# A change to a kernel

A Trainium2 kernel in raw Bass. Each change is traced through the code before it is run; then its result is given, and at the end why.

## The inputs

From the reference program:

~~~python
D_MODEL = 1024
BATCH = 1
SEQ = 256
DEPTH = 2
A_HEADS = 8
A_HEAD_DIM = 64
A_ROT_DIM = A_HEAD_DIM // 4
A_WIDTH = A_HEADS * A_HEAD_DIM
MOBA_BLOCK = 256
MOBA_TOPK = 3
MOBA_Q_CHUNK = 16
B_HEADS = 8
B_NOPE_DIM = 64
B_ROPE_DIM = 32
B_QK_DIM = B_NOPE_DIM + B_ROPE_DIM
B_V_DIM = 64
B_WIDTH = B_HEADS * B_V_DIM
B_Q_RANK = 384
B_KV_RANK = 256
ATTN_Q_BLOCK = 128
ROPE_THETA = 500000.0
N_BRANCH = 2
EPS = 1e-6
NEG = -1e30
D_FF = 2816
N_EXPERTS = 8
EXPERT_TOPK = 2
N_DENSE = (DEPTH + 1) // 2
N_MOE = DEPTH // 2
IN_SPLITS = (A_WIDTH, A_WIDTH, A_WIDTH, B_Q_RANK, B_KV_RANK, B_ROPE_DIM, N_BRANCH * D_MODEL)
IN_WIDTH = sum(IN_SPLITS)
SPLIT_IDX = tuple(int(v) for v in np.cumsum(IN_SPLITS)[:-1])
kernel_name = "hybrid_moba_mla_gated_moe_block"
_drawn_inputs = setup_inputs
def setup_inputs(seed: int = 0) -> dict:
    key = jax.random.key(seed)
    ks = jax.random.split(key, 24)
    f32 = jnp.float32
    def w(k, shape, fan_in):
        return jax.random.normal(k, shape, f32) * (fan_in ** -0.5)
    def g(k, shape):
        return 1.0 + 0.1 * jax.random.normal(k, shape, f32)
    return {
        "x": jax.random.normal(ks[0], (BATCH, SEQ, D_MODEL), f32),
        "attn_norm": g(ks[1], (DEPTH, D_MODEL)),
        "w_in": w(ks[2], (DEPTH, D_MODEL, IN_WIDTH), D_MODEL),
        "moba_q_norm": g(ks[3], (DEPTH, A_HEAD_DIM)),
        "moba_k_norm": g(ks[4], (DEPTH, A_HEAD_DIM)),
        "mla_cq_norm": g(ks[5], (DEPTH, B_Q_RANK)),
        "w_uq": w(ks[6], (DEPTH, B_Q_RANK, B_HEADS * B_QK_DIM), B_Q_RANK),
        "mla_ckv_norm": g(ks[7], (DEPTH, B_KV_RANK)),
        "w_ukv": w(ks[8], (DEPTH, B_KV_RANK, B_HEADS * (B_NOPE_DIM + B_V_DIM)), B_KV_RANK),
        "mla_q_norm": g(ks[9], (DEPTH, B_QK_DIM)),
        "mla_k_norm": g(ks[10], (DEPTH, B_QK_DIM)),
        "w_branch_a": w(ks[11], (DEPTH, A_WIDTH, D_MODEL), A_WIDTH),
        "w_branch_b": w(ks[12], (DEPTH, B_WIDTH, D_MODEL), B_WIDTH),
        "w_out": w(ks[13], (DEPTH, D_MODEL, D_MODEL), D_MODEL),
        "ffn_norm": g(ks[14], (DEPTH, D_MODEL)),
        "dense_w_gate_up": w(ks[15], (N_DENSE, D_MODEL, 2 * D_FF), D_MODEL),
        "dense_w_down": w(ks[16], (N_DENSE, D_FF, D_MODEL), D_FF),
        "router_w": w(ks[17], (N_MOE, D_MODEL, N_EXPERTS), D_MODEL),
        "expert_w_gate_up": w(ks[18], (N_MOE, N_EXPERTS, D_MODEL, 2 * D_FF), D_MODEL),
        "expert_w_down": w(ks[19], (N_MOE, N_EXPERTS, D_FF, D_MODEL), D_FF),
    }
def setup_inputs(seed=0):
    import zlib
    import numpy as np
    out = dict(_drawn_inputs(seed))
    spreads = {}
    factors = {}
    for name, (base, spread) in spreads.items():
        noise = np.random.default_rng([zlib.crc32(name.encode()), seed]).standard_normal(out[name].shape)
        drawn = base * np.exp(spread * noise) if base else spread * noise
        out[name] = __import__('jax').numpy.asarray(drawn.astype(out[name].dtype))
    for name, factor in factors.items():
        out[name] = (out[name] * factor).astype(out[name].dtype)
    return out
~~~

## The kernel

This version passes the check below. Parts that the changes do not touch are left out, as marked.

~~~python
import math
from contextlib import ExitStack
import numpy as np
import concourse.bass as bass
from concourse import mybir
# ... lines 6 to 11 stand in the diff
P = 128
D = 1024
T = 256
NT = T // P
DT = D // P
# ... lines 17 to 27 left out
OFF_Q, OFF_K, OFF_V, OFF_LOW = 0, WIDTH, 2 * WIDTH, 3 * WIDTH
OFF_GATE = OFF_LOW + LOW
DFF = 2816
NEXP, TOPK = 8, 2
CAP = 128
PASSES = -(-T // CAP)
ITEMS = NEXP * PASSES
FF_W = (512, 512, 512, 512, 384, 384)
FF_AT = (0, 512, 1024, 1536, 2048, 2432)
# ... lines 37 to 63 left out
U = {key[:3]: u for u, key in enumerate(UNITS)}
# ... lines 65 to 81 left out
        lo, hi = pieces(FF - 1 if p in (4, 5) else (p - 10) // 6)[p % 2]
        return (hi - lo) * D
    return 4 * FF_W[p // 6]
def loads_of(i, p):
    if isinstance(i, int) and i == 0:
        return 16 * (unit_no(0, p) // E_RAW + 1)
# ... lines 88 to 94 stand in the diff
    _at += _n
NCONST = _at
def constants():
    c = np.zeros((P, NCONST), np.float32)
    def put(name, a):
        c[:, CONST[name][0]:CONST[name][1]] = a
    i = np.arange(P)
# ... lines 102 to 109 stand in the diff
        ang = (np.arange(T, dtype=np.float32)[:, None] * inv[None, :]).astype(np.float64)
        cos, sin = np.cos(ang), np.sin(ang)
        both = lambda a, b: np.concatenate([a, b], 1).reshape(NT, P, rot).transpose(1, 0, 2).reshape(P, NT * rot)
        put(f"cos_{name}", both(cos, cos))
        put(f"sin_{name}", both(-sin, sin))
    e = np.arange(NEXP)
    put("lower8", (e[None, :] < e[:, None]).reshape(1, -1))
    put("token", i[:, None] + P * np.arange(NT)[None, :])
# ... lines 118 to 120 left out
        self.bank, self.fill, self.free, self.done = bank, fill, free, done
# ... lines 122 to 124 left out
    def use(self, bank, evacs=1, fills=1):
# ... lines 126 to 132 left out
def trunk(nc, a, out, h_rows):
# ... lines 134 to 191 left out
    tile["route"] = banks.use(0)
# ... lines 193 to 205 left out
    with ExitStack() as ctx:
        def sb(name, shape, dt=F32):
            return ctx.enter_context(nc.sbuf_tensor(name, shape, dt))
        def sem(name):
            return ctx.enter_context(nc.semaphore(name))
        def placed(name, shape, dt=F32):
            addr = -(-nc.sbuf_base // 32) * 32
            return addr, sb(name, shape, dt)
        def over(name, shape, at, dt=F32R):
            return nc.alloc_sbuf_tensor_at(name, shape, dt, offset=at)
        ps = [ctx.enter_context(nc.psum_tensor(f"ps{b}", [P, 512], F32)) for b in range(8)]
        x = sb("x_res", [P, NT, D])
        h = sb("h_scaled", [P, NT, D])
        hT_at, hT_hi = placed("hT_hi", [P, DT, T], F32R)
        hT_lo = sb("hT_lo", [P, DT, T], F32R)
        hT = [hT_hi, hT_lo]
        w_hi = [sb(f"w_hi{q}", [P, UNIT], F32R) for q in range(SPLIT)]
        w_lo = [sb(f"w_lo{q}", [P, UNIT], F32R) for q in range(SPLIT)]
        raw = [sb(f"raw{r}", [P, UNIT]) for r in range(RAW)]
        MIX_COLS = 20224
        mix_at, mix = placed("mix", [P, MIX_COLS])
        cst = sb("cst", [P, NCONST])
        gcol = sb("gcol", [P, 2 * (2 * DT + 5)])
        g_heads = sb("g_heads", [P, DEPTH, 2 * A_DIM + 2 * B_DIM])
# ... lines 230 to 235 stand in the diff
        ident = con("ident")
        ms_x, rs_x = small[:, 0:2], small[:, 2:4]
# ... lines 238 to 244 left out
        top = [0]
# ... lines 246 to 251 left out
        o_gate = part(2 * DT * T)
        gate = mix[:, o_gate:o_gate + 2 * DT * T].rearrange("p (m c) -> p m c", m=2 * DT)
# ... lines 254 to 267 left out
        yT = [over(f"yT_{n}", [P, DT, T], mix_at + 4 * o_) for n, o_ in (("hi", o_qka), ("lo", o_qkb))]
        merged = [over(f"merged_{n}", [P, DT, T], mix_at + 4 * (o_tb + DT * T * j)) for j, n in enumerate(("hi", "lo"))]
# ... lines 270 to 274 left out
        top[0] = 0
# ... lines 276 to 280 left out
        top[0] = 0
        o = part(512)
        e_act = mix[:, o:o + 512]
# ... lines 284 to 287 left out
        sel = mix[:, o:o + NT * CAP].rearrange("p (t c) -> p t c", t=NT)
        o = part(6 * (ITEMS + 2))
        route = mix[:, o:o + 6 * (ITEMS + 2)].rearrange("p (q i) -> p q i", q=6)
        o = part(12)
        stage = mix[:, o:o + 6]
        gate_next, gate_now = mix[:, o + 7:o + 8], mix[:, o + 8:o + 9]
        o = part(16 * 5)
        r16 = [mix[:, o + 16 * j:o + 16 * j + 16].rearrange("p (t e) -> p t e", t=NT) for j in range(5)]
# ... lines 296 to 316 left out
        drained = [sem(f"bank{b}_drained") for b in range(8)]
# ... lines 318 to 377 left out
        rows_added = sem("rows_added")
        route_exp = sem("route_exp")
# ... lines 380 to 385 stand in the diff
        def view(b, *shape):
            n = math.prod(shape)
            flat = ps[b][:, 0:n]
            return flat if len(shape) == 1 else flat.rearrange("p (a c) -> p a c", a=shape[0])
# ... lines 390 to 396 left out
        G0 = {"attn": 0, "ffn": DT, "cq": 2 * DT, "ckv": 2 * DT + 3}
        GN = {"attn": DT, "ffn": DT, "cq": 3, "ckv": 2}
        GL = 2 * DT + 5
# ... lines 400 to 406 left out
        def _(sp):
            def rows(ap):
                return ap.rearrange("(k p) c -> p k c", p=P)
            def source(kind, x0, x1):
                if kind == "low":
                    return 2, LOW, a["w_in"][x0, x1 * 2 * P:(x1 + 1) * 2 * P, OFF_LOW:OFF_LOW + LOW]
                if kind in ("q", "k", "v"):
                    at = {"q": OFF_Q, "k": OFF_K, "v": OFF_V}[kind]
                    return 4, WIDTH, a["w_in"][x0, x1 * 4 * P:(x1 + 1) * 4 * P, at:at + WIDTH]
# ... lines 416 to 420 left out
                if kind == "g":
                    return DT, 2 * P, a["w_in"][x0, :, OFF_GATE + 2 * P * x1:OFF_GATE + 2 * P * (x1 + 1)]
# ... lines 423 to 426 left out
                if kind == "gu":
                    at, w = FF_AT[x0] + (x1 // 2) * DFF, FF_W[x0]
                    return 4, w, a["dense_w_gate_up"][0, (x1 % 2) * 4 * P:(x1 % 2 + 1) * 4 * P, at:at + w]
# ... lines 430 to 439 left out
            def load_up(i, p, e, j, piece, first):
                w, at, half = FF_W[j], FF_AT[j] + (piece // 2) * DFF, piece % 2
# ... lines 442 to 451 left out
            def raw_free(i, p):
                n = unit_no(i, p)
                if isinstance(n, int) and n < E_RAW:
                    if n < RAW:
                        sp.wait_ge(split, NU - RAW + n + 1)
                    elif n == RAW:
                        sp.wait_ge(merged_ready, DT * DEPTH)
# ... lines 459 to 489 left out
        def _(pe):
            def fill(t):
                pe.wait_ge(drained[t.bank], t.free)
# ... lines 493 to 495 left out
            def evacuated(t):
                pe.wait_ge(drained[t.bank], t.done)
# ... lines 498 to 522 left out
            def mixer(l):
# ... lines 524 to 612 left out
                def gates(k):
# ... lines 614 to 618 left out
                    for kt in range(DT):
                        at = kt * 2 * P + (k % 2) * P
# ... lines 621 to 656 left out
                def turn_y(b):
                    for quad in range(2):
                        evacuated(tile["y", l, 2 * b + quad])
                    for j in range(2):
                        t_ = tile["yT", l, b, j]
                        start(t_)
                        for m in range(2):
                            for t in range(NT):
                                last = pe.transpose(ps[t_.bank][:, (2 * m + t) * P:(2 * m + t + 1) * P],
                                                    y[:, b, t, (2 * j + m) * P:(2 * j + m + 1) * P], ident)
                        last.then_inc(filled[t_.bank], 1)
                def branch(m, b):
# ... lines 669 to 677 left out
                    for kt in range(4):
                        at = kt * 4 * P + (m % 4) * P
                        last = three_w(ps[t_.bank][:, b * T:(b + 1) * T], u, slice(at, at + P),
# ... lines 681 to 685 left out
                def kv_up(t):
                    u = U["ukv", l, 0]
                    for half in range(2):
                        t_ = tile["ukv", l, t, half]
                        start(t_)
                        for r in range(2):
                            at = r * D + half * 512
                            last = three(ps[t_.bank][:, :], own(lowT, 3 + r, t), u, slice(at, at + 512), r == 0, r == 1)
# ... lines 694 to 711 left out
                    branch(m, 0)
                turn_y(1)
# ... lines 714 to 721 stand in the diff
                        u = U["wo", l, w]
                        if t == 0:
                            ready(u)
                        for kk in range(2):
                            kt = 2 * w + kk
                            if t == 0:
                                pe.wait_ge(merged_ready, DT * l + kt + 1)
                            for half in range(2):
# ... lines 730 to 732 left out
                                at = kk * D + half * 512
                                last = three(ps[t_.bank][:, :], own(merged, kt, t), u, slice(at, at + 512), kt == 0, kt == DT - 1)
                                if kt == DT - 1:
# ... lines 736 to 743 left out
            def turn_x(t):
                for half in range(2):
# ... lines 746 to 748 left out
                    for m in range(4):
                        kt = 4 * half + m
                        last = pe.transpose(ps[t_.bank][:, m * P:(m + 1) * P], x[:, t, kt * P:(kt + 1) * P], ident)
                    last.then_inc(filled[t_.bank], 1)
            def dense():
                def gate_up(j, p, t):
                    u, w = U["gu", j, p], FF_W[j]
                    for kk in range(4):
                        kt = 4 * (p % 2) + kk
                        last = three(ps[2 * (p // 2) + t][:, 0:w], own(hT, kt, t), u, slice(kk * w, (kk + 1) * w),
                                     kt == 0, kt == DT - 1)
                    return last
                def turn(j):
                    pe.wait_ge(d_hid_done, 2 * j + 2)
                    for t in range(NT):
                        for b in range(BLOCKS[j]):
                            last = pe.transpose(ps[(4 if j == 0 else 2) + t][:, b * P:(b + 1) * P],
                                                d_hid[:, t, b * P:(b + 1) * P], ident)
                        last.then_inc(d_turn, 1)
                def down(j, p, t, half, b):
                    lo = pieces(j)[p][0]
                    at = (b - lo) * D + half * 512
                    return three(ps[4 + 2 * t + half][:, :], own(d_hidT[j % 2], b, t), U["dn", j, p], slice(at, at + 512),
# ... lines 772 to 818 left out
            def routing():
                r_ = tile["route"]
                for t in range(NT):
# ... lines 822 to 828 left out
                    for kt in range(DT):
                        last = pe.matmul(ps[r_.bank][:, t * NEXP:(t + 1) * NEXP], xT[:, kt, t * P:(t + 1) * P],
                                         router[:, kt, :], start=kt == 0, stop=kt == DT - 1)
# ... lines 832 to 839 stand in the diff
                total = ps[n_.bank]
                pe.matmul(total[:, 0:16], before, every[:, 0:16], start=True, stop=False, skip_group_check=True)
                pe.matmul(total[:, 8:16], every, every[:, 0:8], start=False, stop=False, skip_group_check=True)
                pe.wait_ge(sel_bits, 1)
                pe.matmul(bank[:, 0:8], before, chosen[:, 0, :], start=True, stop=True, skip_group_check=True)
                pe.matmul(bank[:, 8:16], every, chosen[:, 0, :], start=True, stop=False, skip_group_check=True)
                pe.matmul(bank[:, 8:16], before, chosen[:, 1, :], start=False, stop=True, skip_group_check=True).then_inc(filled[t_.bank], 1)
                for t in range(NT):
                    cols = slice(8 * t, 8 * t + 8)
                    pe.matmul(total[:, cols], every, chosen[:, 0, :], start=False, stop=False, skip_group_check=True)
                    last = pe.matmul(total[:, cols], every, chosen[:, 1, :], start=False, stop=True, skip_group_check=True)
                last.then_inc(filled[n_.bank], 1)
# ... lines 852 to 856 left out
            def gate_up_e(i, j, first):
# ... lines 858 to 860 left out
                for piece in range(4):
# ... lines 862 to 864 left out
                    for kk in range(4):
                        kt = 4 * (piece % 2) + kk
                        last = three_e(ps[piece // 2][:, 0:w], [part_[:, kt, :] for part_ in eT], q,
                                       slice(kk * w, (kk + 1) * w), kt == 0, kt == DT - 1)
                    last.then_inc(e_used, 1)
            def down_e(i, j, first):
# ... lines 871 to 873 left out
                for piece, (lo, hi) in enumerate(pieces(j)):
                    p = dn_pos(j) + piece
                    pe.wait_ge(e_split, unit_no(i, p) + 1)
                    for b in range(lo, hi):
                        for half in range(2):
                            at = (b - lo) * D + half * 512
                            last = three_e(ps[4 + half][:, :], [part_[:, b, :] for part_ in e_hidT], split_of(p, first),
                                           slice(at, at + 512), j + b == 0, False)
                    last.then_inc(e_used, 1)
            def down_last(i):
                pe.wait_ge(e_turned, i * FF)
                for piece, (lo, hi) in enumerate(pieces(FF - 1)):
                    p = dn_pos(FF - 1) + piece
                    pe.wait_ge(e_split, unit_no(i, p) + 1)
                    for b in range(lo, hi):
                        for half in range(2):
                            at = (b - lo) * D + half * 512
                            last = three_e(ps[4 + half][:, :], [part_[:, b, :] for part_ in e_hidT], split_of(p, False),
                                           slice(at, at + 512), False, b == BLOCKS[-1] - 1)
                    last.then_inc(e_used, 1)
            def turn_e(i, j, first):
# ... lines 895 to 897 left out
                for b in range(BLOCKS[j]):
                    last = pe.transpose(ps[2][:, b * P:(b + 1) * P], e_hid[:, b * P:(b + 1) * P], ident)
                last.then_inc(turn_done, 1)
            def places(no):
                pe.wait_ge(sel_ready, no)
                for t in range(NT):
                    last = pe.matmul(ps[3][:, 0:2], sel[:, t, :], stage[:, 2 + 2 * t:4 + 2 * t], start=t == 0, stop=t == NT - 1)
                last.then_inc(meta_done, 1)
            def turn_rows(arrived_):
                pe.wait_ge(rows_in, arrived_)
                for g in range(2):
                    for m in range(4):
                        last = pe.transpose(ps[6 + g][:, m * CAP:(m + 1) * CAP], x_rows[:, (4 * g + m) * P:(4 * g + m + 1) * P],
# ... lines 911 to 917 stand in the diff
                        cols = slice((4 * g + m) * P, (4 * g + m + 1) * P)
                        for t in range(NT):
                            last = pe.matmul(ps[6 + g][:, m * CAP:(m + 1) * CAP], h[:, t, cols], sel[:, t, :], start=t == 0,
# ... lines 921 to 936 left out
            def finish_items(i):
                pe.wait_ge(e_turned, i * FF + FF)
                pe.wait_ge(e_split, i * PER_ITEM + PER_ITEM)
                for half in range(2):
                    for piece, (lo, hi) in enumerate(pieces(FF - 1)):
                        for b in range(lo, hi):
                            at = (b - lo) * D + half * 512
                            last = three_e(ps[4 + half][:, :], [part_[:, b, :] for part_ in e_hidT],
                                           split_of(piece, False), slice(at, at + 512), False, b == BLOCKS[-1] - 1)
# ... lines 946 to 948 left out
            pe.transpose(ps[7][:, 0:2 * GL], gcol_rows, ident[0:2 * GL, 0:2 * GL]).then_inc(gcol_turned, 1)
# ... lines 950 to 955 left out
            for b in range(8):
                pe.wait_ge(drained[b], bank_done[b])
# ... lines 958 to 969 left out
        def _(act):
# ... lines 971 to 977 left out
            def copy_out(dst, t_, src):
                act.copy(dst, src).then_inc(drained[t_.bank], 1)
            def hi(u):
                act.wait_ge(raw_in[u % RAW], 16 * (u // RAW + 1))
                if u >= SPLIT:
                    act.wait_ge(*unit_use(u - SPLIT))
                act.copy(w_hi[u % SPLIT][:, 0:SIZE[u]], raw[u % RAW][:, 0:SIZE[u]]).then_inc(hi_ready, 1)
            def square(n, t):
                if n == 0:
                    act.wait_ge(x_in[t], 16)
                for half in range(2) if n else ():
                    t_ = tile["dense", t, half] if n == 2 else tile["wo", n // 2, t, half]
                    act.wait_ge(drained[t_.bank], t_.done)
# ... lines 991 to 1008 left out
            def mixer(l):
                u0 = U["low", l, 0]
# ... lines 1011 to 1048 left out
                for half in range(2):
                    for t in range(NT):
                        t_ = tile["uq", l, t, half]
                        full(t_)
                        at = (2 * t + half) * n
# ... lines 1054 to 1074 left out
                hi(u0 + 16)
                act.wait_ge(kr_placed, l + 1)
                for t in range(NT):
                    for half in range(2):
                        t_ = tile["ukv", l, t, half]
                        act.wait_ge(drained[t_.bank], t_.done)
# ... lines 1081 to 1084 left out
                for k in range(16):
# ... lines 1086 to 1092 left out
                    if k % 2:
# ... lines 1094 to 1098 left out
                        copy_out(gate[:, 2 * g:2 * g + 2, :], t_, view(t_.bank, 2, T))
                        if g < 7:
                            hi(u0 + 17 + g)
# ... lines 1102 to 1109 left out
                for g in range(8):
                    t_ = tile["gate", l, g]
                    act.wait_ge(drained[t_.bank], t_.done)
                both = gate.rearrange("p (b m) c -> p b (m c)", b=2)
                for j in range(4):
                    part_ = both[:, :, j * 2 * T:(j + 1) * 2 * T]
                    act.activation(part_, part_, ACT.Sigmoid).then_inc(gate_ready, 1)
# ... lines 1117 to 1127 stand in the diff
                    t_ = tile["y", l, k // 4]
                    act.wait_ge(filled[t_.bank], t_.fill)
                else:
                    act.wait_ge(pv_done, 12 * l + k - k // 4 + 1)
            def turned_y(l, b):
                for j in range(2):
                    t_ = tile["yT", l, b, j]
                    full(t_)
                    act.copy(yT[0][:, 4 * b + 2 * j:4 * b + 2 * j + 2, :], view(t_.bank, 2, T)).then_inc(yT_hi_set, 1)
            def dense():
                def silu(j, t):
# ... lines 1139 to 1141 left out
                    act.activation(d_act[:, t, 0:FF_W[j]], ps[t][:, 0:FF_W[j]], ACT.Silu).then_inc(d_silu, 1)
                def turned_high(j):
                    for t in range(NT):
                        act.wait_ge(d_turn, 2 * j + t + 1)
                        act.copy(d_hidT[j % 2][0][:, 0:BLOCKS[j], t * P:(t + 1) * P],
                                 view((4 if j == 0 else 2) + t, BLOCKS[j], P)).then_inc(d_turned_hi, 1)
# ... lines 1148 to 1157 left out
            def turned_x(t):
                t_ = tile["xT", t, 0]
                full(t_)
                copy_out(xT[:, 0:4, t * P:(t + 1) * P], t_, view(t_.bank, 4, P))
# ... lines 1162 to 1173 left out
            at = 0
            for w, n in (("moba_q_norm", A_DIM), ("moba_k_norm", A_DIM), ("mla_q_norm", B_DIM), ("mla_k_norm", B_DIM)):
                act.dma_start(g_heads[:, :, at:at + n], a[w].partition_broadcast(P)).then_inc(heads_in, 16)
                at += n
            act.dma_start(router[:, :, :], a["router_w"][0].rearrange("(k p) e -> p k e", p=P)).then_inc(router_in, 16)
            act.wait_ge(gcol_set, 1)
# ... lines 1180 to 1187 stand in the diff
            hi(30)
            hT_high(1, 0)
# ... lines 1190 to 1209 left out
                act.wait_ge(h_gained, t + 1)
                act.dma_start(h_rows[t * P:(t + 1) * P, :], h[:, t, :]).then_inc(h_out, 16)
# ... lines 1212 to 1217 stand in the diff
                    act.wait_ge(gath_done, i * 2 + (g + 1))
                    act.copy(eT[0][:, 4 * g:4 * g + 4, :], view(6 + g, 4, CAP)).then_inc(gath_hi, 1)
            def silu_e(i, j, first):
# ... lines 1221 to 1223 left out
                act.activation(e_act[:, 0:FF_W[j]], ps[0][:, 0:FF_W[j]], ACT.Silu).then_inc(e_silu, 1)
            def turned_high_e(no, blocks):
                act.wait_ge(turn_done, no)
                act.copy(e_hidT[0][:, 0:blocks, :], view(2, blocks, CAP)).then_inc(e_turned_hi, 1)
# ... lines 1228 to 1232 left out
            def item(i, first=False):
# ... lines 1234 to 1236 left out
                for p in order:
# ... lines 1238 to 1241 left out
                    if p == 0:
                        if not first:
                            act.wait_ge(e_used, i * PER_ITEM - 4)
                        gathered(i)
# ... lines 1246 to 1271 left out
        def _(dve):
            steps = [0]
            def step(ins):
                steps[0] += 1
                ins.then_inc(dve_step, 1)
                dve.wait_ge(dve_step, steps[0])
            def full(t_):
                dve.wait_ge(filled[t_.bank], t_.fill)
            def lo(u):
                q, m = u % SPLIT, SIZE[u]
                dve.wait_ge(hi_ready, u + 1)
                dve.tensor_tensor(w_lo[q][:, 0:m], raw[u % RAW][:, 0:m], w_hi[q][:, 0:m].bitcast(F32),
                                  ALU.subtract).then_inc(split, 1)
# ... lines 1285 to 1287 left out
            def hT_low(n, t):
                for g in range(2):
                    t_ = tile["hT", n, t, g]
                    dve.wait_ge(hT_hi_set, 16 * n + 8 * t + 4 * g + 4)
                    for m in range(4):
                        kt = 4 * g + m
                        cols = slice(t * P, (t + 1) * P)
                        dve.scalar_tensor_tensor(
                            out=hT_lo[:, kt, cols], in0=ps[t_.bank][:, m * P:(m + 1) * P], scalar=gain(*NORM_GAIN[n], kt),
                            in1=hT_hi[:, kt, cols].bitcast(F32), op0=ALU.mult, op1=ALU.subtract).then_inc(drained[t_.bank], 1)
            def head_pieces(l, w):
# ... lines 1299 to 1324 left out
                def total():
                    step(dve.tensor_tensor(x12, x12, tmp, ALU.add))
                    dve.sem_inc(qk_normed, 1)
                return [scale, gains, cross, straight, total]
            def mixer(l):
                u0 = U["low", l, 0]
# ... lines 1331 to 1335 left out
                for t in range(NT):
                    for j, (lo_, hi) in enumerate(((0, Q_RANK), (Q_RANK, Q_RANK + KV_RANK))):
                        t_ = tile[("cq", "ckv")[j], l, t]
                        dve.wait_ge(drained[t_.bank], t_.done)
# ... lines 1340 to 1346 left out
                def heads_a(w):
                    for t in range(NT):
                        t_ = tile["qk"[w], l, t]
                        dve.wait_ge(drained[t_.bank], t_.done)
                    for piece in head_pieces(l, w):
                        piece()
                def softmax_max(k):
# ... lines 1354 to 1358 left out
                    ins = dve.scalar_tensor_tensor(out=sc[:, k % 2, :], in0=ps[t_.bank][:, 0:3 * P], scalar=scale,
                                                   in1=con("mask"), op0=ALU.mult, op1=ALU.add)
                    ins.then_inc(drained[t_.bank], 1)
                    dve.wait_ge(drained[t_.bank], t_.done)
# ... lines 1363 to 1372 left out
                for j, rs in enumerate(((0, 1), (2,), (3, 4))):
                    t_ = tile["lowT", l, j]
                    dve.wait_ge(lowT_hi_set, 5 * l + rs[-1] + 1)
                    for n, r in enumerate(rs):
                        g = gain(l, "cq", r) if r < 3 else gain(l, "ckv", r - 3)
                        dve.scalar_tensor_tensor(out=lowT[1][:, r, :], in0=ps[t_.bank][:, n * T:(n + 1) * T], scalar=g,
                                                 in1=lowT[0][:, r, :].bitcast(F32), op0=ALU.mult, op1=ALU.subtract).then_inc(
                            drained[t_.bank], 1)
                lo(u0 + 12)
                heads_a(1)
                lo(u0 + 13)
                sum_squares(2)
                lo(u0 + 14)
                for k in range(AHEAD):
                    softmax_max(k)
                lo(u0 + 15)
                sum_squares(3)
                for t in range(NT):
                    for half in range(2):
                        t_ = tile["uq", l, t, half]
                        dve.wait_ge(drained[t_.bank], t_.done)
                def take_y(quad):
# ... lines 1395 to 1397 left out
                    step(dve.reciprocal(inv, row_sum[:, b, :, 4 * q:4 * q + 4]))
                    t_ = tile["y", l, quad]
                    full(t_)
                    dve.tensor_tensor(y[:, b, :, q * T:(q + 1) * T].rearrange("p t (h c) -> p t h c", c=A_DIM),
                                      ps[t_.bank][:, :].rearrange("p (t h c) -> p t h c", t=NT, c=A_DIM),
                                      inv.unsqueeze(3).broadcast_to([P, NT, 4, A_DIM]), ALU.mult).then_inc(drained[t_.bank], 1)
                def yT_low(b):
                    for j in range(2):
# ... lines 1406 to 1408 left out
                        dve.tensor_tensor(yT[1][:, ms, :], view(t_.bank, 2, T), yT[0][:, ms, :].bitcast(F32),
                                          ALU.subtract).then_inc(drained[t_.bank], 1)
                pieces_b = head_pieces(l, 2) + head_pieces(l, 3)
                splits = {5 + 2 * n: u0 + 16 + n for n in range(6)}
# ... lines 1413 to 1421 left out
                        yT_low(0)
                lo(u0 + 22)
# ... lines 1424 to 1430 stand in the diff
                                      ALU.subtract).then_inc(merged_ready, 1)
                for m in range(DT):
# ... lines 1433 to 1435 left out
                    if m > 1:
                        dve.wait_ge(merged_ready, DT * l + m - 1)
                    pair = prod[:, m % 2, :].rearrange("p (b c) -> p b c", b=2)
                    gates = gate.rearrange("p (b m) c -> p m b c", b=2)[:, m, :, :]
                    ins = dve.tensor_tensor(pair, view(t_.bank, 2, T), gates, ALU.mult)
                    ins.then_inc(drained[t_.bank], 1)
                    dve.wait_ge(drained[t_.bank], t_.done)
# ... lines 1443 to 1452 stand in the diff
                    t_ = tile[(*key, t, half)]
                    if key[0] == "dense":
# ... lines 1455 to 1458 left out
                    dve.tensor_tensor(xs, xs, ps[t_.bank][:, :], ALU.add).then_inc(drained[t_.bank], 1)
            def dense():
# ... lines 1461 to 1465 left out
                def turned_low(j):
                    for t in range(NT):
# ... lines 1468 to 1470 left out
                        dve.tensor_tensor(parts[1], view((4 if j == 0 else 2) + t, BLOCKS[j], P), parts[0].bitcast(F32),
# ... lines 1472 to 1482 left out
            def turned_x(t):
                t_ = tile["xT", t, 1]
                full(t_)
                dve.tensor_copy(xT[:, 4:8, t * P:(t + 1) * P], view(t_.bank, 4, P)).then_inc(drained[t_.bank], 1)
# ... lines 1487 to 1501 left out
            dve.wait_ge(gcol_set, 1)
            hT_low(0, 0)
# ... lines 1504 to 1511 stand in the diff
            dve.tensor_tensor(router[:, :, :], router[:, :, :], ffn.unsqueeze(2).broadcast_to([P, DT, NEXP]),
                              ALU.mult).then_inc(router_set, 1)
# ... lines 1514 to 1543 left out
            dve.memset(route[:, 0:2, ITEMS + 1:ITEMS + 2], -1.0)
            dve.memset(route[:, 2:6, ITEMS + 1:ITEMS + 2], 0.0)
            for t in range(NT):
                dve.tensor_copy(route[:, 2 + 2 * t, 0:ITEMS + 1], con("token")[:, t:t + 1].broadcast_to([P, ITEMS + 1]))
            t_ = tile["route"]
            full(t_)
            lg, less, tmp16, chosen, ex = r16[0], r16[1], r16[2], r16[3], r16[4]
            dve.tensor_tensor(lg, view(t_.bank, NT, NEXP), rs_x.unsqueeze(2).broadcast_to([P, NT, NEXP]),
                              ALU.mult).then_inc(drained[t_.bank], 1)
            dve.wait_ge(drained[t_.bank], t_.done)
            other = lg.unsqueeze(2).broadcast_to([P, NT, NEXP, NEXP])
            own = lg.unsqueeze(3).broadcast_to([P, NT, NEXP, NEXP])
            lower = con("lower8").rearrange("p (e j) -> p e j", e=NEXP).unsqueeze(1).broadcast_to([P, NT, NEXP, NEXP])
            dve.tensor_tensor(r128[0], other, own, ALU.is_gt)
            step(dve.tensor_tensor(r128[1], other, own, ALU.is_equal))
# ... lines 1559 to 1565 stand in the diff
            dve.wait_ge(route_exp, 1)
            sign, others = tmp16, lg
            dve.tensor_scalar(sign, chosen, 2.0, -1.0, ALU.mult, ALU.add)
            dve.tensor_scalar(others, chosen, -1.0, 1.0, ALU.mult, ALU.add)
            step(dve.tensor_tensor(ex, ex, chosen, ALU.mult))
            step(dve.reduce_sum(r2[1], ex, AX_X))
            step(dve.reciprocal(r2[2], r2[1]))
            step(dve.tensor_tensor(ex, ex, r2[2].unsqueeze(2).broadcast_to([P, NT, NEXP]), ALU.mult))
            t_ = tile["rank"]
            full(t_)
            dve.tensor_tensor(sign, sign, view(t_.bank, NT, NEXP), ALU.mult).then_inc(drained[t_.bank], 1)
            n_ = tile["total"]
# ... lines 1578 to 1594 stand in the diff
                dve.wait_ge(staged, n_staged)
            def places_now(added):
                if added is not None:
# ... lines 1598 to 1600 left out
            def places_next(no, moved=None):
                if moved is not None:
                    dve.wait_ge(meta_now, moved)
                dve.wait_ge(meta_done, no)
                dve.tensor_copy(rows_next[:, :], ps[3][:, 0:1])
                dve.tensor_copy(gate_next, ps[3][:, 1:2]).then_inc(meta_next, 1)
            def one_hot(column, n_staged):
                stage_item(stage, column, n_staged)
# ... lines 1609 to 1616 stand in the diff
                for g in range(2):
                    dve.wait_ge(gath_hi, i * 2 + (g + 1))
                    cols = slice(4 * g, 4 * g + 4)
                    dve.tensor_tensor(eT[1][:, cols, :], view(6 + g, 4, CAP), eT[0][:, cols, :].bitcast(F32),
                                      ALU.subtract).then_inc(gath_lo, 1)
            def hidden_e(i, j, used):
# ... lines 1623 to 1625 left out
                dve.tensor_tensor(e_hid[:, 0:w], e_act[:, 0:w], ps[1][:, 0:w], ALU.mult).then_inc(hid_done, 1)
            def turned_low_e(no, blocks):
                dve.wait_ge(e_turned_hi, no)
                dve.tensor_tensor(e_hidT[1][:, 0:blocks, :], view(2, blocks, CAP), e_hidT[0][:, 0:blocks, :].bitcast(F32),
                                  ALU.subtract).then_inc(e_turned, 1)
            def item(i, first=False):
                for p in range(PER_ITEM):
                    if first and p in (4, 5):
                        continue
                    if not (first and p < SPLIT):
                        split_low_e(i, p, first)
# ... lines 1637 to 1643 stand in the diff
                        hidden_e(i, 0, unit_no(i, 3) + 1)
                    if p == 9:
                        turned_low_e(i * FF + 1, BLOCKS[0])
                    if p > 9 and p % 6 == 0 and p < PER_ITEM:
                        hidden_e(i, p // 6 - 1, unit_no(i, p - 3) + 1)
                    if p == 12:
                        one_hot(i + 2, i + 2)
                    if p > 9 and p % 6 == 3:
                        turned_low_e(i * FF + p // 6, BLOCKS[p // 6 - 1])
                    if p == 20:
                        places_now(None if first else i * 16)
                        places_next(i + 2, i + 1)
            def finish_items(i):
                low_of_unit(i * PER_ITEM + (PER_ITEM - 1), raw_of(0, False), split_of(0, False), unit_size(4))
# ... lines 1658 to 1663 stand in the diff
                item(i)
            with dve.If(last > NEXP - 1):
# ... lines 1666 to 1669 left out
        def _(pool):
            pool.memset(half_neg[:, :], -0.5).then_inc(half_set, 1)
            pool.wait_ge(half_set, 1)
            def rstd(dst, src, parts, ms_sem, n, done):
                for lo, hi, width in parts:
                    last = pool.tensor_scalar(dst[:, lo:hi], src[:, lo:hi], 1.0 / width, EPS, ALU.mult, ALU.add)
# ... lines 1676 to 1679 left out
            def norm_rs(n):
                for t in range(NT):
                    pool.wait_ge(norm_sq, 2 * n + t + 1)
                    pool.tensor_scalar(rs_x[:, t:t + 1], ms_x[:, t:t + 1], 1.0, EPS, ALU.mult, ALU.add).then_inc(norm_ms, 1)
# ... lines 1684 to 1686 left out
            for l in range(DEPTH):
# ... lines 1688 to 1690 left out
                for w in range(4):
                    if w == 2:
                        for t in range(NT):
                            t_ = tile["ckv", l, t]
                            pool.wait_ge(drained[t_.bank], t_.done)
# ... lines 1696 to 1709 left out
            def add_rows(y_no):
                pool.wait_ge(y_out, y_no)
                pool.indirect_dma_start(out[0], bass.IndirectOffsetOnAxis(rows_now[:, :], 0), y_rows, None,
                                        compute_op=ALU.add).then_inc(rows_added, 16)
# ... lines 1714 to 1748 left out
~~~

## The check

Each version is built for the chip and then run in the instruction-level simulator with its race detector on. The run must end, and the outputs must be finite and agree with the reference within bounds. A version can fail by a data race, a semaphore race, a deadlock, NaN or inf, wrong values, a read of memory that it has not written, or a refusal by the build. The simulator fills memory that was never written with NaN and refuses most reads of bytes that still belong to an earlier tile. The race detector takes semaphore waits and drains, with what follows from them, as order. Queue order serves between TensorE's matmuls and transposes, except in the row-tile case below; on another engine it does not order a compute instruction's write after an earlier compute instruction's read, whatever the distance. It also counts as data races, when nothing orders them, two engines on one PSUM bank and 32-partition quadrant, reads included; two matmuls from different row tiles of one tiling mode into one bank and quadrant; and two Pool instructions in which different Q7 cores both read or both write the same 16 partitions, the cores being counted from each operand's start partition. A wait on an engine's compute instruction covers its earlier compute instructions. Most reads of SBUF or PSUM bytes last written under another tensor's name are refused, padding included.

## Change 1, to the kernel above

~~~diff
--- before.py
+++ after.py
@@ -6,6 +6,7 @@
 F32 = mybir.dt.float32
 F32R = mybir.dt.float32r
 I32 = mybir.dt.int32
+BF16 = mybir.dt.bfloat16
 ALU = mybir.AluOpType
 ACT = mybir.ActivationFunctionType
 AX_X = mybir.AxisListType.X
@@ -88,7 +89,7 @@
     return i * (16 * PER_ITEM // E_RAW) + 16 * ((p - 2) // E_RAW + 1)
 CONST = {}
 _at = 0
-for _name, _n in (("ident", P), ("mask", 3 * P), ("earlier", P), ("ones", P), ("slot_no", CAP),
+for _name, _n in (("ident", P), ("mask", 3 * P), ("earlier", P // 2), ("ones", P // 2), ("slot_no", CAP),
                   ("cos_a", NT * A_ROT), ("sin_a", NT * A_ROT), ("cos_b", NT * B_ROT),
                   ("sin_b", NT * B_ROT), ("lower8", NEXP * NEXP), ("token", NT)):
     CONST[_name] = (_at, _at + _n)
@@ -102,8 +103,9 @@
     put("ident", np.eye(P))
     diag = np.where(i[None, :] <= i[:, None], 0.0, NEG)
     put("mask", np.concatenate([diag, np.zeros((P, P)), diag], 1))
-    put("earlier", i[:, None] < i[None, :])
-    put("ones", 1.0)
+    halves = lambda a: (np.asarray(a, np.float32).view(np.uint32) >> 16).astype(np.uint16).view(np.float32)
+    put("earlier", halves(i[:, None] < i[None, :]))
+    put("ones", halves(np.ones((P, P))))
     put("slot_no", np.arange(CAP)[None, :])
     for name, rot in (("a", A_ROT), ("b", B_ROT)):
         inv = (THETA ** (-np.arange(0, rot, 2, dtype=np.float64) / rot)).astype(np.float32)
@@ -230,6 +232,7 @@
         router = sb("router", [P, DT, NEXP])
         small = sb("small", [P, 212])
         half_neg = sb("half_neg", [P, 16])
+        chosen_b = sb("chosen_b", [P, NT, NEXP], BF16)[:, :, :]
         gcol_rows = mix[0:2 * (2 * DT + 5), MIX_COLS - P:MIX_COLS]
         def con(name):
             return cst[:, CONST[name][0]:CONST[name][1]]
@@ -380,6 +383,7 @@
         sel_bits = sem("sel_bits")
         route_ready = sem("route_ready")
         items_known = sem("items_known")
+        first_sel = sem("first_sel")
         sel_ready = sem("sel_ready")
         staged = sem("staged")
         dve_step = sem("dve_step")
@@ -714,8 +718,8 @@
                 branch(3, 0)
                 for m in range(4):
                     branch(m, 1)
-                for m in range(4, DT):
-                    for b in range(2):
+                for b in range(2):
+                    for m in range(4, DT):
                         branch(m, b)
                 for t in range(NT):
                     for w in range(4):
@@ -832,8 +836,7 @@
                 last.then_inc(filled[r_.bank], 1)
                 t_ = tile["rank"]
                 start(t_)
-                chosen = r16[3]
-                before, every = con("earlier"), con("ones")
+                chosen, before, every = chosen_b, con("earlier").bitcast(BF16), con("ones").bitcast(BF16)
                 bank = ps[t_.bank]
                 n_ = tile["total"]
                 start(n_)
@@ -911,7 +914,7 @@
                                             ident)
                     last.then_inc(gath_done, 1)
             def gather_first():
-                pe.wait_ge(sel_ready, 1)
+                pe.wait_ge(first_sel, 1)
                 pe.wait_ge(h_gained, NT)
                 for g in range(2):
                     for m in range(4):
@@ -1117,11 +1120,10 @@
                     if j == 1:
                         hi(u0 + 24)
                 for m in range(DT):
+                    if m in (1, 3, 4):
+                        hi(u0 + {1: 25, 3: 26, 4: 27}[m])
                     act.wait_ge(merged_sum, DT * l + m + 1)
                     act.copy(merged[0][:, m, :], prod[:, m % 2, 0:T]).then_inc(merged_hi_set, 1)
-                    if m in (3, 4):
-                        hi(u0 + 22 + m)
-                hi(u0 + 27)
                 hi(u0 + 28)
             def used_values(l, k):
                 if k % 4 == 3:
@@ -1180,8 +1182,8 @@
             hT_high(0, 0)
             hi(1)
             hi(2)
+            hi(3)
             hT_high(0, 1)
-            hi(3)
             mixer(0)
             square(1, 0)
             hi(29)
@@ -1212,6 +1214,7 @@
             act.dma_start(out[0].rearrange("(t p) c -> p t c", p=P), x[:, :, :]).then_inc(x_out, 16)
             act.wait_ge(route_ready, 1)
             act.activation(r16[4], r16[1], ACT.Exp).then_inc(route_exp, 1)
+            act.activation(e_act[:, 0:16], r16[1].rearrange("p t e -> p (t e)"), ACT.Silu)
             copy_high_e(0, 3, True)
             def gathered(i):
                 for g in range(2):
@@ -1424,7 +1427,6 @@
                 take_y(3)
                 lo(u0 + 23)
                 yT_low(1)
-                lo(u0 + 24)
                 def merged_low(m):
                     dve.wait_ge(merged_hi_set, DT * l + m + 1)
                     dve.tensor_tensor(merged[1][:, m, :], prod[:, m % 2, 0:T], merged[0][:, m, :].bitcast(F32),
@@ -1443,10 +1445,9 @@
                     dve.tensor_tensor(pair[:, 0, :], pair[:, 0, :], pair[:, 1, :], ALU.add).then_inc(merged_sum, 1)
                     if m:
                         merged_low(m - 1)
-                    if m in (4, 5):
-                        lo(u0 + 21 + m)
+                    if m in (0, 2, 4, 5):
+                        lo(u0 + {0: 24, 2: 25, 4: 26, 5: 27}[m])
                 merged_low(DT - 1)
-                lo(u0 + 27)
                 lo(u0 + 28)
             def add_to_x(t, *key):
                 for half in range(2):
@@ -1504,8 +1505,8 @@
             normed(0, 1)
             lo(1)
             lo(2)
+            lo(3)
             hT_low(0, 1)
-            lo(3)
             dve.wait_ge(heads_in, 16 * 4)
             dve.wait_ge(router_in, 16)
             ffn = gcol[:, DEPTH * G0["ffn"] + DT:DEPTH * G0["ffn"] + 2 * DT]
@@ -1559,7 +1560,8 @@
             step(dve.tensor_tensor(r128[1], r128[1], lower, ALU.mult))
             step(dve.tensor_tensor(r128[0], r128[0], r128[1], ALU.add))
             step(dve.reduce_sum(tmp16, r128[0], AX_X))
-            dve.tensor_scalar(chosen, tmp16, TOPK - 0.5, None, ALU.is_lt).then_inc(sel_bits, 1)
+            dve.tensor_scalar(chosen_b, tmp16, TOPK - 0.5, None, ALU.is_lt).then_inc(sel_bits, 1)
+            dve.tensor_scalar(chosen, tmp16, TOPK - 0.5, None, ALU.is_lt)
             step(dve.reduce_max(r2[0], lg, AX_X))
             dve.tensor_tensor(less, lg, r2[0].unsqueeze(2).broadcast_to([P, NT, NEXP]), ALU.subtract).then_inc(route_ready, 1)
             dve.wait_ge(sel_bits, 1)
@@ -1578,17 +1580,22 @@
             full(n_)
             dve.tensor_tensor(others, others, view(n_.bank, NT, NEXP), ALU.mult)
             step(dve.reduce_max(r2[3][:, 0:1], ps[n_.bank][:, 0:8], AX_X))
+            dve.sem_inc(drained[n_.bank], 1)
+            step(dve.tensor_tensor(route[:, 0:2, 1:1 + NEXP], sign, others, ALU.add))
+            for t in range(NT):
+                last = dve.tensor_scalar(sel[:, t, :], con("slot_no"), route[:, t, 1:2], None, ALU.is_equal)
+            last.then_inc(first_sel, 1)
             step(dve.tensor_scalar(r2[4][:, 0:1], r2[3][:, 0:1], float(CAP), float(ITEMS - NEXP), ALU.is_gt, ALU.mult))
             step(dve.tensor_scalar(r2[5][:, 0:1], r2[4][:, 0:1], float(NEXP - 1), None, ALU.add))
             dve.tensor_copy(last_item[0:1, 0:1], r2[5][0:1, 0:1]).then_inc(items_known, 1)
             for k in range(PASSES):
                 at = 1 + k * NEXP
-                dve.scalar_tensor_tensor(out=route[:, 0:2, at:at + NEXP], in0=sign, scalar=float(-k * CAP), in1=others, op0=ALU.add,
-                                         op1=ALU.add)
+                if k:
+                    dve.scalar_tensor_tensor(out=route[:, 0:2, at:at + NEXP], in0=sign, scalar=float(-k * CAP), in1=others,
+                                             op0=ALU.add, op1=ALU.add)
                 for t in range(NT):
                     last = dve.tensor_copy(route[:, 3 + 2 * t, at:at + NEXP], ex[:, t, :])
             step(last)
-            dve.sem_inc(drained[n_.bank], 1)
             slot_no = con("slot_no")
             def stage_item(staged_, column, n_staged):
                 dve.tensor_copy(staged_, route[:, :, bass.ds(column, 1)].rearrange("p q i -> p (q i)")).then_inc(staged, 1)
@@ -1609,8 +1616,8 @@
                 for t in range(NT):
                     last = dve.tensor_scalar(sel[:, t, :], slot_no, stage[:, t:t + 1], None, ALU.is_equal)
                 last.then_inc(sel_ready, 1)
-            one_hot(1, 1)
-            places_next(1)
+            stage_item(stage, 1, 1)
+            dve.sem_inc(sel_ready, 1)
             split_low_e(0, 2, True)
             split_low_e(0, 3, True)
             def gathered(i):
@@ -1637,7 +1644,7 @@
                     if p == 0:
                         if not first:
                             hidden_e(i, -1, i * PER_ITEM - 4)
-                        gathered(i)
+                            gathered(i)
                     if p == 3 and not first:
                         turned_low_e(i * FF, BLOCKS[-1])
                     if p == (8 if first else 6):
@@ -1658,6 +1665,8 @@
                 hidden_e(i, FF - 1, unit_no(i, up_at(FF - 1) + 3) + 1)
                 low_of_unit(i * PER_ITEM + PER_ITEM, raw_of(1, False), split_of(1, False), unit_size(5))
                 turned_low_e(i * FF + FF, BLOCKS[-1])
+            gathered(0)
+            places_next(1)
             item(0, True)
             last = dve.value_load(last_item[0:1, 0:1], min_val=NEXP - 1, max_val=ITEMS - 1)
             with dve.Fori(1, NEXP) as i:
~~~

### Trace

1. The diff, hunk by hunk.
- `BF16` name. Constants `earlier` and `ones` shrink from P to P // 2 fp32 columns each, packed as bf16 pairs by `halves`.
- New SBUF tensor `chosen_b`, [P, 2, 8] bf16. New semaphore `first_sel`.
- PE: branch order for m 4..7 becomes b outer, m inner. Rank and total matmuls take bf16 operands. `gather_first` waits on `first_sel`.
- ACT: `hi(u0+25..27)` move to m = 1, 3, 4 ahead of the merged copy; `hi(3)` moves before `hT_high(0, 1)`; an extra Silu into `e_act[:, 0:16]`.
- DVE: `lo(u0+24..27)` move to m = 0, 2, 4, 5; `lo(3)` moves up; `chosen_b` is written; `route[:, 0:2, 1:9]` and `sel` are written early; the `drained[n_.bank]` increment moves up; `one_hot(1, 1)` becomes `stage_item` plus a `sem_inc`; `gathered(0)` and `places_next(1)` move after `split_low_e` 2 and 3, before `item(0, True)`.

2. Constants. `halves` views a [P, P] fp32 array as uint32, shifts by 16, casts to uint16 and views as fp32: [P, 64]. `put` fills 64 columns. The numpy input `np.asarray(bool, float32)` is contiguous. Words are 0x3F803F80, 0x3F800000, 0x00003F80 or 0: finite, and the last is a subnormal. The constant arrives by DMA into `cst`, which moves raw bits. `con("earlier").bitcast(BF16)` gives [P, 128] bf16, matching the stationary M = 128. `every[:, 0:16]` is 16 bf16 ones. 0 and 1 are exact in bf16. The later offsets in `CONST` follow from `_at`, so nothing else depends on 128.

3. Rank matmuls. All are bf16 × bf16 into fp32 PSUM; sums are at most a few hundred, accumulated in fp32, so exact. `chosen[:, 0, :]` of `chosen_b` is [P, 8]. No mixed fp32/bf16 pair remains: `before, every.[0:16]`, `every, every[:, 0:8]`, `before, chosen`, `every, chosen` are all bf16. Would the builder object to a low-precision matmul? The output is fp32 PSUM. The DVE `tensor_scalar` with `is_lt` into bf16 is an elementwise comparison, not an accumulation. That is legal.

4. `sel_bits`. The PE waits for `sel_bits` 1, incremented by the `chosen_b` write, which is what it now reads. The DVE's own fp32 `chosen` is written by the next instruction, without an increment. Readers: `dve.tensor_scalar(sign, chosen, ...)`, after `step(dve.reduce_max(r2[0], lg, AX_X))`. A wait on a compute instruction covers its engine's earlier compute instructions, and that `step` comes later than the `chosen` write, so the write is covered. Both `tmp16` reads precede it too, so `sign = tmp16` overwriting is ordered. Does a Pool or ACT reader use `chosen`? Only `r16[4]` and `r16[1]` appear on ACT in the printed lines.

5. The new Silu on ACT: `act.activation(e_act[:, 0:16], r16[1]..., ACT.Silu)`. It reads `less` = r16[1] after `route_ready`, and writes `e_act` = `mix[:, o:o+512]`. Does anything else write r16[1] afterwards? `less` is not rewritten in the printed lines. `e_act` is written later by `silu_e` on ACT itself. A write after a write on ACT: the race detector states queue order does not order a write after an earlier read; between two ACT writes the printed rule is silent for that pair, but `silu_e` waits on `e_used`, `e_split` or the like in lines left out. Does the earlier occupant of `mix[0:512]` still matter? `e_act` starts the FFN overlay at `top[0] = 0`. The dense layer's overlay also restarts at 0, and the mixer's too.

6. The occupant question in bytes. The last mixer (l = 1) used `mix` at offset 0; its values were consumed before the `wo` results reached x, on which the route depends. The route matmuls run from `xT` after x was completed, and `less` descends from them. So at `route_ready` the mixer work of layer 1 that feeds x is done. Names: all are slices of `mix`, the same tensor name, except `yT`, `merged` and other `over` tensors. If an `over` tensor lies at column 0, a write by `e_act` under `mix` is a write, and is not refused. Reading `e_act` later is after a full write of FF_W[0] = 512 columns. This closes on dependency.

7. Shape of the Silu: `r16[1]` is [P, 2, 8], rearranged "p t e -> p (t e)" to 16; output [P, 16]. Contiguous, legal. Purpose: the table load moves earlier. Values of `less` are ≤ 0, so the result is finite.

8. Early `route`. `others` is multiplied by the total, with no step; then `step(reduce_max)` covers it and the `sign` multiply. `sem_inc(drained[n_.bank])` after that step: both reads of the bank (`others` multiply and `reduce_max`) are complete. Then `step(tensor_tensor(route[:, 0:2, 1:9], sign, others, add))`. For k = 0 the old formula was sign + (-0) + others, the same value. Earlier writes to route on DVE: memsets of columns ITEMS+1, copies to q = 2 and 4; the new write hits q 0:2, columns 1..8.

9. `sel` for item 0: `sel[:, t, :] = slot_no == route[:, t, 1:2]`. Previously `one_hot(1, 1)` staged column 1, so stage[:, t] = route[:, t, 1]. Same value. The scalar pointer is fp32 [P, 1], written under the completed `step`. Does `sel` get overwritten before its readers finish? Next write is `one_hot(i + 2, i + 2)` at p == 12 of item 0: column 2, `sel_ready` 2. Readers: `gather_first` and `places(1)`. `gathered(0)` waits `gath_hi` 2, descending from `gath_done` 2, and `places_next(1)` waits `meta_done` 1. Both precede `item(0, True)` on DVE. The overwrite is ordered.

10. `sel_ready` 1: `stage_item(stage, 1, 1)` copies with `then_inc(staged, 1)`, then `dve.wait_ge(staged, n_staged)`; then `dve.sem_inc(sel_ready, 1)`. The PE's `places(1)` waits `sel_ready` ≥ 1 and reads `sel` and `stage[:, 2:6]`. The stage copy is after the `sel` writes on DVE, and its completion covers them, so the wait carries both. Stage needs route[3 + 2t] columns: `step(last)` covers the `ex` copies. The Fori counts stay: `sel_ready` reaches 1, then 2.

11. Deadlock check around the move. DVE now does `split_low_e` 2 and 3, then `gathered(0)`, then `places_next(1)`. Does PE issue `gather_first` before `places(1)`, or the reverse? Either way `meta_done` needs `sel_ready` 1 and `gath_done` needs `first_sel`, `h_gained`; all DVE increments come earlier than those waits provided `h_gained` does. ACT's `gathered(0)` comes in `item` at p == 0 after `copy_high_e(0, 3, True)`, and `split_low_e(0, 3)` needs that copy, which precedes. ACT in `item(0)` may do other p first by `order`, in a left-out line; the first item's early units are copied high before. Formerly DVE reached `gathered(0)` at p == 0 with `split_low_e` skipped for p < SPLIT, after `places_next(1)`, so the position is nearly the same; only `places_next(1)` moves, from before the splits to after `gathered(0)`. `rows_next` readers come after `meta_next`, which is later, with no DVE wait on them in between.

12. Mixer weights. ACT: hi(24) at j == 1 of gates, hi(25) before m = 1 copy, 26 before 3, 27 before 4, 28 last. DVE: yT_low(1), then m = 0: pair, sum, then lo(24); m = 1; m = 2: sum, merged_low(1), lo(25); m = 4: lo(26); 5: lo(27). PE: is branch(m, 0) and (m, 1) dependent on units 24 on? With 4 column blocks per 512-wide unit, `at = (m % 4) * P`, branch weights are a-low, b-low, a-high, b-high: units 22, 23, 24 and 25 or so, with wo 4 units.

13. Count of units: 12 low/qkv..., gates 8 from u0+16 or so; hi(u0 + 17 + g) for g < 7 gives up to 23; 24 at gate j == 1; 25, 26, 27, 28 last. Next is unit 29 (`hi(29)` after mixer 0). wo has w = 0..3, four units 25..28; so branch units are 21..24: (m//4, b) units. Check against item 12: `lo(u0 + 22)`, `lo(u0 + 23)` before the merge loop agree with branch units 21 to 24.

14. SPLIT is in a left-out line. `if not (first and p < SPLIT)` beside explicit `split_low_e(0, 2)` and `(0, 3)` implies 4. Could moving `hi(25)` ahead of the m = 1 copy close a cycle? `hi(25)` waits for the use of unit 21, last read by `branch(3, 0)`, which waits on no merge. `hi(26)`, before copy 3, waits for unit 22, last read by `branch(3, 1)`. `hi(27)`, before copy 4, waits for unit 23, last read now by `branch(7, 0)`. If tile 7 takes tile 3's bank, that needs DVE's m = 3 product, which needs `merged_ready` 8l + 2, hence copy 1, already issued. No cycle. `hi(28)` waits for unit 24 after all copies.

15. Raw slots: `lo(24)` waits `hi_ready` 25 from the gate phase, after m = 0, whose product needs units 21 and 22 only; tile 4 needs `branch(4, 1)` with unit 24, split by then. `lo(25)` at m = 2 waits for `hi(25)`, before copy 1, which `merged_low(1)` already needed. `lo(26)` at m = 4 follows copy 3; `lo(27)` at m = 5 follows copy 4. The order 24, 25, 26, 27, 28 is kept, so `split` counts units correctly.

16. PSUM with b outer: four tiles m = 4..7 stay open together, each half in columns `b * T`. The opening order `branch(0..3, 0)`, then b = 1, already keeps four open. The PSUM page says `first_mm` clears the whole bank's bits; each b = 0 group has finished before its bank's b = 1 group begins, so no open sum is lost. Whether tiles 4..7 have four distinct banks is set in a left-out line; the printed lines show no collision.

17. Startup. `hi(3)` and `lo(3)` move ahead of the second transposed half on both engines alike; `hi(3)` has u < SPLIT and waits only for its load, and `lo(3)` follows `hi(3)`. Neither waits on `hT_high(0, 1)`.

18. The Silu against `silu_e` on ACT: `silu_e` for item 0 depends on gate matmuls that read `eT`, copied by ACT with `gath_hi` after the Silu. That chain orders the two writes. Space: the constants fall by 512 bytes a partition, `chosen_b` adds 32 before padding.

19. Weighing. No step met a fault. The riskiest new access is PE reading `sel` in `gather_first` while DVE later rewrites it; `gathered(0)` and `places_next(1)` before `item(0, True)` close it. The residue is bank assignment for tiles 4..7 and the unit count, both unprinted; a wrong one would show as a deadlock. The forecast is a pass.

Verdict before the run: it passes the check (chance of passing: 80 in 100).

### Result

The version passed the check. It also gave the right result on a Trainium2 chip.

## Why change 1 passed

A near version was refused by the build:

~~~text
AssertionError: ran out of SBUF while allocating tensor every_b (dt.bfloat16[128, 128]); need 256B, have 224B (base=229120, top=229344)
  line 1759, in kernel: build(nc, {n: a.shape for n, a in arrays.items()})
  line 1752, in build: trunk(nc, args, out, h_rows)
  line 234, in trunk: before_b, every_b = sb("before_b", [P, P], BF16), sb("every_b", [P, P], BF16)
  line 209, in sb: return ctx.enter_context(nc.sbuf_tensor(name, shape, dt))
~~~

From that version to this one:

~~~diff
--- before.py
+++ after.py
@@ -90,5 +90,5 @@
 CONST = {}
 _at = 0
-for _name, _n in (("ident", P), ("mask", 3 * P), ("earlier", P), ("ones", P), ("slot_no", CAP),
+for _name, _n in (("ident", P), ("mask", 3 * P), ("earlier", P // 2), ("ones", P // 2), ("slot_no", CAP),
                   ("cos_a", NT * A_ROT), ("sin_a", NT * A_ROT), ("cos_b", NT * B_ROT),
                   ("sin_b", NT * B_ROT), ("lower8", NEXP * NEXP), ("token", NT)):
@@ -104,6 +104,7 @@
     diag = np.where(i[None, :] <= i[:, None], 0.0, NEG)
     put("mask", np.concatenate([diag, np.zeros((P, P)), diag], 1))
-    put("earlier", i[:, None] < i[None, :])
-    put("ones", 1.0)
+    halves = lambda a: (np.asarray(a, np.float32).view(np.uint32) >> 16).astype(np.uint16).view(np.float32)
+    put("earlier", halves(i[:, None] < i[None, :]))
+    put("ones", halves(np.ones((P, P))))
     put("slot_no", np.arange(CAP)[None, :])
     for name, rot in (("a", A_ROT), ("b", B_ROT)):
@@ -232,6 +233,5 @@
         small = sb("small", [P, 212])
         half_neg = sb("half_neg", [P, 16])
-        before_b, every_b = sb("before_b", [P, P], BF16), sb("every_b", [P, P], BF16)
-        chosen_b = sb("chosen_b", [P, NT, NEXP], BF16)
+        chosen_b = sb("chosen_b", [P, NT, NEXP], BF16)[:, :, :]
         gcol_rows = mix[0:2 * (2 * DT + 5), MIX_COLS - P:MIX_COLS]
         def con(name):
@@ -386,5 +386,4 @@
         first_sel = sem("first_sel")
         sel_ready = sem("sel_ready")
-        masks_set = sem("masks_set")
         staged = sem("staged")
         dve_step = sem("dve_step")
@@ -838,6 +837,5 @@
                 t_ = tile["rank"]
                 start(t_)
-                chosen, before, every = chosen_b, before_b, every_b
-                pe.wait_ge(masks_set, 1)
+                chosen, before, every = chosen_b, con("earlier").bitcast(BF16), con("ones").bitcast(BF16)
                 bank = ps[t_.bank]
                 n_ = tile["total"]
@@ -1510,6 +1508,4 @@
             lo(3)
             hT_low(0, 1)
-            dve.tensor_copy(before_b[:, :], con("earlier"))
-            dve.tensor_copy(every_b[:, :], con("ones")).then_inc(masks_set, 1)
             dve.wait_ge(heads_in, 16 * 4)
             dve.wait_ge(router_in, 16)
~~~

The change moves the rank and total matmuls to bf16 operands in an SBUF that is nearly full, so space is where it could most easily break.

The near version's message shows this. With `before_b` placed, the base was 229120 and the top 229344, so `every_b` needed 256 bytes and had 224. Before either tensor, 480 bytes were free. The three new tensors need 256 + 256 + 32 = 544, which is 64 too many.

This version allocates neither mask. `("earlier", P // 2), ("ones", P // 2)` and `halves` pack the same 128 bf16 values into 64 fp32 words, and `con("earlier").bitcast(BF16)` reads them back as [P, 128]. `cst` shrinks by 512 bytes a partition and `chosen_b` adds 32, so the total falls by 480. The limit comes from the message and the byte counts from the code.

The packing keeps the values exact: 1.0 is 0x3F80 in its upper half and 0 is 0. The two `tensor_copy` conversions and `masks_set` go away with the tensors.

The trace in hindsight. Step 18 decided the space: 512 bytes saved against 32 added, both correct.

False: step 2, "0x00003F80 or 0". `i[:, None] < i[None, :]` gives zeros and then ones along a row, so no pair is a one followed by a zero; only 0x3F803F80, 0x3F800000 and 0 occur.

False: step 12, "units 22, 23, 24 and 25 or so"; step 13 itself puts them at 21 to 24.

False: step 13, "gates 8 from u0+16 or so". That would be 16 to 23, overlapping its own 21 to 24.

Steps 5, 11, 13, 14 and 16 rested partly on left-out lines. The pass shows that in the simulator the unit order and the banks of tiles 4 to 7 cause no fault and that there is no deadlock; it does not show which units or banks they are.

To carry over. When a kernel with almost no free SBUF gains bf16 copies of constants, add up the new tensors against the free bytes; packing the bf16 halves into the existing fp32 constant block and bitcasting it can lower the total instead.
